# A change to a kernel

A Trainium2 kernel in Tile. Each change is traced through the code before it is run; then its result is given, and at the end why.

## The inputs

From the reference program:

~~~python
D_MODEL = 1024
BATCH = 1
SEQ = 2048
DEPTH = 1
D_MIX = D_MODEL
HEAD_DIM = 64
ATTN_WIDTH = D_MIX // 2
ATTN_HEADS = ATTN_WIDTH // HEAD_DIM
CONV_DIM = D_MIX - ATTN_WIDTH
CONV_GROUPS = 8
CONV_K = 3
D_FF = 2816
BLOCK_Q = 128
EPS = 1e-6
N_MOD = 6
IN_SPLITS = (ATTN_WIDTH, 2 * ATTN_WIDTH, 3 * ATTN_WIDTH, 3 * ATTN_WIDTH + ATTN_HEADS,
             3 * ATTN_WIDTH + ATTN_HEADS + CONV_DIM, 3 * ATTN_WIDTH + ATTN_HEADS + 2 * CONV_DIM)
D_IN = 3 * ATTN_WIDTH + ATTN_HEADS + 3 * CONV_DIM
kernel_name = "hymba_fox_shortconv_convffn_adaln"
_drawn_inputs = setup_inputs
def setup_inputs(seed: int = 0) -> dict:
    key = jax.random.key(seed)
    ks = jax.random.split(key, 16)
    f32 = jnp.float32
    nrm = lambda k, shape, std: jax.random.normal(k, shape, f32) * std
    return {
        "x": nrm(ks[0], (BATCH, SEQ, D_MODEL), 1.0),
        "c": nrm(ks[1], (BATCH, D_MODEL), 1.0),
        "w_ada": nrm(ks[2], (DEPTH, D_MODEL, N_MOD * D_MODEL), 0.5 * D_MODEL ** -0.5),
        "b_ada": nrm(ks[3], (DEPTH, N_MOD * D_MODEL), 0.02),
        "norm1_g": 1.0 + nrm(ks[4], (DEPTH, D_MODEL), 0.02),
        "w_in": nrm(ks[5], (DEPTH, D_MODEL, D_IN), D_MODEL ** -0.5),
        "b_forget": jax.random.uniform(ks[6], (DEPTH, ATTN_HEADS), f32, 1.0, 4.0),
        "q_norm_g": 1.0 + nrm(ks[7], (DEPTH, HEAD_DIM), 0.02),
        "k_norm_g": 1.0 + nrm(ks[8], (DEPTH, HEAD_DIM), 0.02),
        "conv_mix_w": nrm(ks[9], (DEPTH, CONV_K, CONV_DIM), CONV_K ** -0.5),
        "w_out": nrm(ks[10], (DEPTH, D_MIX, D_MODEL), D_MIX ** -0.5),
        "norm2_g": 1.0 + nrm(ks[11], (DEPTH, D_MODEL), 0.02),
        "w_up": nrm(ks[12], (DEPTH, D_MODEL, 2 * D_FF), D_MODEL ** -0.5),
        "ffn_conv_w": nrm(ks[13], (DEPTH, CONV_K, 2 * D_FF), CONV_K ** -0.5),
        "w_down": nrm(ks[14], (DEPTH, D_FF, D_MODEL), D_FF ** -0.5),
    }
def setup_inputs(seed=0):
    import zlib
    import numpy as np
    out = dict(_drawn_inputs(seed))
    spreads = {}
    factors = {'norm1_g': 6.038,
     'q_norm_g': 200.0,
     'k_norm_g': 200.0,
     'norm2_g': 63.172,
     'b_forget': 57.136}
    for name, (base, spread) in spreads.items():
        noise = np.random.default_rng([zlib.crc32(name.encode()), seed]).standard_normal(out[name].shape)
        drawn = base * np.exp(spread * noise) if base else spread * noise
        out[name] = __import__('jax').numpy.asarray(drawn.astype(out[name].dtype))
    for name, factor in factors.items():
        out[name] = (out[name] * factor).astype(out[name].dtype)
    return out
~~~

## The kernel

This version passes the check below. Parts that the changes do not touch are left out, as marked.

~~~python
from contextlib import ExitStack
from itertools import chain
import concourse.bass as bass
import concourse.tile as tile
from concourse import mybir
from concourse.masks import make_identity
from concourse._compat import with_exitstack
F32 = mybir.dt.float32
F32R = mybir.dt.float32r
F16 = mybir.dt.float16
BF16 = mybir.dt.bfloat16
I32 = mybir.dt.int32
AF = mybir.ActivationFunctionType
ALU = mybir.AluOpType
AX = mybir.AxisListType
PSUM = bass.MemoryType.PSUM
DRAM = bass.MemoryType.DRAM
P = 128
S = 2048
D = 1024
H = 8
DH = 64
AW = 512
CD = 512
DFF = 2816
NT = S // P
KD = D // P
NPAIR = DFF // P
EPS = 1e-6
# ... lines 30 to 36 left out
HS = 1.0
LINES = 528
NTEMP = 7
# ... lines 40 to 59 left out
):
    nc = tc.nc
    V, A, G, T = nc.vector, nc.scalar, nc.gpsimd, nc.tensor
    x, c, out = x[0], c[0:1], out[0]
    w_ada, b_ada, w_in, w_out, w_up, w_down = w_ada[0], b_ada[0:1], w_in[0], w_out[0], w_up[0], w_down[0]
    b_forget, ffn_conv_w, conv_mix_w = b_forget[0:1], ffn_conv_w[0], conv_mix_w[0]
    const = ctx.enter_context(tc.tile_pool(name="const", bufs=1))
    edge = ctx.enter_context(tc.tile_pool(name="edge", bufs=1, side="right"))
    edge.tile([P, 120], F32, name="edge")
    dram = ctx.enter_context(tc.tile_pool(name="dram", bufs=1, space=DRAM))
    q_hi = dram.tile([P, 4, S], F16, name="q_hi")
    q_lo = dram.tile([P, 4, S], F16, name="q_lo")
    k_hi = dram.tile([P, 4, S], F16, name="k_hi")
    k_lo = dram.tile([P, 4, S], F16, name="k_lo")
# ... lines 74 to 78 left out
    x1_sc = [dram.tile([P, D], F32, name=f"x1_sc{i}") for i in range(NT)]
    y_sc = [dram.tile([P, S], F32, name=f"y_sc{i}") for i in range(NPAIR)]
    ident = const.tile([P, P], F32, name="ident")
# ... lines 82 to 84 left out
    ones = const.tile([P, P], F32, name="ones")
# ... lines 86 to 88 left out
    G.affine_select(out=maskb, in_=maskb, pattern=[[-1, P]], compare_op=ALU.is_ge, fill=NEG, base=0, channel_multiplier=1)
# ... lines 90 to 94 left out
    a2 = const.tile([P, KD], F32, name="a2")
    sh2 = const.tile([P, KD], F32, name="sh2")
    cact = const.tile([P, KD], F32, name="cact")
    gq = const.tile([P, 2], F32, name="gq")
    qk = cst[:, 96:102]
    rg = cst[:, 104:112]
    gates = const.tile([P, 2 * D], F32, name="gates")
# ... lines 102 to 105 left out
    vmax = const.tile([P, NT], F32, name="vmax")
    vs = const.tile([P, 1], F32, name="vs")
    vi = const.tile([P, 1], F32, name="vi")
    def rsqrt_steps(pool, v, n, tag):
        b = pool.tile([P, 16], I32, tag=tag + "b", name=tag + "b")[:, 0:n]
        y = pool.tile([P, 16], F32, tag=tag + "y", name=tag + "y")[:, 0:n]
        t = pool.tile([P, 16], F32, tag=tag + "t", name=tag + "t")[:, 0:n]
        yield V.tensor_scalar(b, v.bitcast(I32), 1, None, op0=ALU.logical_shift_right)
        yield V.tensor_scalar(y.bitcast(I32), b, -1.0, 1597463007.0, op0=ALU.mult, op1=ALU.add)
        yield V.tensor_scalar(v, v, -0.5, None, op0=ALU.mult)
        for it in range(3):
            yield V.tensor_tensor(t, y, y, op=ALU.mult)
            yield V.tensor_tensor(t, t, v, op=ALU.mult)
            yield V.scalar_tensor_tensor(v if it == 2 else y, t, 1.5, y, op0=ALU.add, op1=ALU.mult)
    def rsqrt(*args):
        for _ in rsqrt_steps(*args):
            pass
    def pool_copy(dst, src):
        G.tensor_scalar(dst, src, 1.0, 0.0, op0=ALU.mult, op1=ALU.add)
    K = tc.keep_in_program_order
    def mm3(acc, ah, al, bh, bl, first, last, pin=True):
        for a, b, st, sp in ((ah, bh, first, False), (ah, bl, False, False), (al, bh, False, last)):
            ins = T.matmul(acc, lhsT=a, rhs=b, start=st, stop=sp)
            if pin:
                K(ins)
    st = ExitStack()
    end = ctx.enter_context(ExitStack())
    with ExitStack() as ph:
        hap = tc.tile_pool(name="ha", bufs=1, side="right")
        ha = hap.__enter__()
        wpool = ph.enter_context(tc.tile_pool(name="wpool", bufs=8))
        ps_t = ph.enter_context(tc.tile_pool(name="ps_t", bufs=2, space=PSUM))
        ps_m = ph.enter_context(tc.tile_pool(name="ps_m", bufs=6, space=PSUM))
# ... lines 139 to 146 left out
        def w_slice(src, shape):
            raw = wpool.tile(shape, F32, tag="wr", name="wr", bufs=4)
            nc.sync.dma_start(raw, src)
            return w_split(raw, shape)
        def w_split(raw, shape, eng=V):
            hi, lo = [
# ... lines 153 to 158 left out
        with ExitStack() as pa:
# ... lines 160 to 167 left out
            rows = lambda v: v.rearrange("a (r k) -> (a r) k", k=P)
# ... lines 169 to 172 left out
            def load_x(ch):
                for i in range(4 * ch, 4 * ch + 4):
                    x_t.append((wap_pool if ch == 1 else ap).tile([P, D], F32, tag="x", name="x_t", bufs=4))
# ... lines 176 to 189 left out
            def modulation(j, other=()):
# ... lines 191 to 198 left out
                raw = wap_pool.tile([P, LINES], F32, tag="wvr", name="wvr", bufs=4)[:, 0 : AW + H]
                nc.sync.dma_start(raw, w_in[j * P : (j + 1) * P, 2 * AW : 3 * AW + H])
                acc = [wap_pool.tile([P, 2 * P], F32, tag=f"mo{e}", name="acc", bufs=2) for e in range(2)]
# ... lines 202 to 219 left out
                K(A.activation(
                    a1[:, j : j + 1], pmod[:, 1:2], AF.Identity,
                    bias=bg[:, j : j + 1], scale=cst[:, 48 + j : 49 + j],
                ))
                wv.append(w_split(raw, [P, AW + H], V if j % 2 else G))
            def normalize(ch):
                ss = ap.tile([P, 16], F32, tag="ss", name="ss", bufs=2)[:, 0:4]
                for t in range(4):
                    i = ch * 4 + t
                    junk = ap.tile([P, D], BF16, tag="junk", name="junk")
# ... lines 230 to 242 left out
                hf32 = ap.tile([P, 512], F32, tag="hf", name="hf32", bufs=2)
# ... lines 244 to 257 left out
            early = [[ps_m.tile([P, 512], F32, tag="mm", name="pv") for _ in range(2)] for _ in range(3)]
# ... lines 259 to 283 left out
            for ch in range(4):
# ... lines 285 to 291 left out
                for t in range(4):
# ... lines 293 to 297 left out
                    else:
                        pv = [ps_m.tile([P, 512], F32, tag="mm", name="pv") for _ in range(2)]
                        for k in range(KD):
                            value_products(pv, ch, t, k)
                            first = {3: 1, 6: 2, 11: 3}
# ... lines 303 to 326 left out
        bp = ph.enter_context(tc.tile_pool(name="bp", bufs=2))
# ... lines 328 to 333 left out
        V.tensor_tensor(e_, e_, f2, op=ALU.max)
        A.activation(e_, e_, AF.Exp, scale=-1.0)
        V.tensor_scalar(s_, e_, 2.0, None, op0=ALU.add)
        V.reciprocal(s_, s_)
        V.tensor_tensor(s_, s_, e_, op=ALU.mult)
        V.tensor_tensor(e_, s_, s_, op=ALU.mult)
# ... lines 340 to 342 left out
        V.scalar_tensor_tensor(p_, p_, 1.0, s_, op0=ALU.add, op1=ALU.mult)
        V.tensor_scalar(e_, f2, 0.0, None, op0=ALU.min)
        V.scalar_tensor_tensor(f2, p_, -2.0, e_, op0=ALU.mult, op1=ALU.add)
        tri = bp.tile(n, F32, tag="p_", name="tri", bufs=1)
        G.affine_select(out=tri, in_=ones, pattern=[[1, P]], compare_op=ALU.is_ge, fill=0.0, base=0, channel_multiplier=-1)
# ... lines 348 to 360 left out
        def running_sum():
# ... lines 362 to 364 left out
        def running_offset():
# ... lines 366 to 372 left out
        gm = bp.tile([2, 2], F32, name="gm", bufs=1)
        def largest_gains():
# ... lines 375 to 378 left out
        def gain_scales():
# ... lines 380 to 392 left out
        def largest_value():
# ... lines 394 to 398 left out
        def value_scale():
# ... lines 400 to 407 left out
        def value_tile(i):
            vt = bp.tile([P, AW], F32, tag="tf", name="vt")
            nc.sync.dma_start(vt, v_sc[i * P : (i + 1) * P, :])
            def split():
                vo = bp.tile([P, H, P], F16, tag="th", name="vo")
                v3 = vt.rearrange("p (h d) -> p h d", d=DH)
                A.activation(vo[:, :, 0:DH], v3, AF.Copy, scale=vs)
                V.scalar_tensor_tensor(vo[:, :, DH:P], v3, vs, vo[:, :, 0:DH], op0=ALU.mult, op1=ALU.subtract)
                nc.sync.dma_start(
                    v16_sc[:, i * P : (i + 1) * P, :, :].rearrange("r p a d -> p r a d"),
                    vo.rearrange("p (r a) d -> p r a d", a=2),
                )
            return split
        splits = []
        def value_tiles(i):
            if splits:
# ... lines 424 to 430 stand in the diff
                for j in range(4):
                    K(T.transpose(
                        pt[:, j * P : (j + 1) * P], qn[:, 2 * j : 2 * j + 2, :].rearrange("p h d -> p (h d)"), ident
                    ))
                tf = bp.tile([P, 512], F32, tag="tf", name="tf")
                th = bp.tile([P, 512], F16, tag="th", name="th")
                tl = bp.tile([P, 512], F16, tag="tl", name="tl")
                A.activation(tf, pt, AF.Copy, scale=gain)
                pool_copy(th, tf)
                V.tensor_tensor(tl, tf, th, op=ALU.subtract)
                for dst, src in ((dst_hi, th), (dst_lo, tl)):
                    nc.sync.dma_start(dst[:, :, i * P : (i + 1) * P], src.rearrange("p (j n) -> p j n", j=4))
            normed = []
            for i in range(NT):
                ch, t = divmod(i, 4)
                acc = ps_m.tile([P, 512], F32, tag="mm", name="acc")
# ... lines 447 to 453 stand in the diff
                a3 = acc.rearrange("p (h d) -> p h d", d=DH)
                sq = bp.tile([P, 512], F32, tag="z", name="sq")
                A.activation(sq, acc, AF.Square)
                r = bp.tile([P, 16], F32, tag="r", name="r")[:, 0:H]
                V.tensor_reduce(r, sq.rearrange("p (h d) -> p h d", d=DH), axis=AX.X, op=ALU.add)
                V.tensor_scalar(r, r, 1.0 / DH, EPS, op0=ALU.mult, op1=ALU.add)
                rsqrt(bp, r, H, "rq")
                qn = bp.tile([P, H, DH], F32, tag="qn", name="qn")
                V.tensor_tensor(qn, a3, r.unsqueeze(2).broadcast_to([P, H, DH]), op=ALU.mult)
                normed.append((i, qn))
                if i in hooks:
# ... lines 465 to 471 stand in the diff
                    value_tiles(NT)
            return finish_last
        def modulate(m):
            col, q = ((3, 0), (4, 1), (2, 2), (5, 3))[m // 4][0] * D, m % 4
            acc = bp.tile([P, 256], F32, tag="mo", name="mo", bufs=2)
            for k in range(KD):
                wm = bp.tile([P, 256], F32, tag="wm", name="wm")
                nc.sync.dma_start(wm, w_ada[k * P : (k + 1) * P, col + q * 256 : col + (q + 1) * 256])
                if k == 0:
                    V.tensor_scalar(acc, wm, cact[:, 0:1], None, op0=ALU.mult)
                else:
                    V.scalar_tensor_tensor(acc, wm, cact[:, k : k + 1], acc, op0=ALU.mult, op1=ALU.add)
# ... lines 484 to 497 left out
            def rows():
# ... lines 499 to 504 left out
        def piece():
            if pieces:
                pieces.pop(0)()
            if taken[1] < 16:
                pieces.append(modulate(taken[1]))
# ... lines 510 to 513 left out
        def magnitudes():
            while up_tiles:
                n, t = up_tiles.pop(0)
                K(A.activation(t, t, AF.Abs, accum_out=l1[:, n : n + 1]))
                seen[0] = n + 1
# ... lines 519 to 525 stand in the diff
            t, u = [bp.tile([P, KD], F32, tag=n, name="abs", bufs=1) for n in ("p_", "s_")]
            for src, dst in ((a2, t), (sh2, u)):
                V.tensor_scalar(dst, src, -1.0, None, op0=ALU.mult)
                V.tensor_tensor(dst, dst, src, op=ALU.max)
            V.scalar_tensor_tensor(t, t, 32.0, u, op0=ALU.mult, op1=ALU.add)
            V.tensor_reduce(m[:, 0:1], t, axis=AX.X, op=ALU.max)
            V.tensor_reduce(m[:, 1:2], l1, axis=AX.X, op=ALU.max)
            yield
            pt = ps_t.tile([P, 512], F32, tag="tr", name="pt")
            K(T.transpose(pt[0:2, 0:P], m, ident))
            V.tensor_reduce(gm[:, 0:1], pt[0:2, 0:P], axis=AX.X, op=ALU.max)
            V.tensor_scalar(gm, ident[0:2, 0:2], gm[:, 0:1], None, op0=ALU.mult)
            yield
            pt = ps_t.tile([P, 512], F32, tag="tr", name="pt")
            K(T.matmul(pt[:, 0:2], lhsT=ones[0:2, :], rhs=gm, start=True, stop=True))
            r = rg[:, 0:2]
            V.tensor_scalar(r, pt[:, 0:2], 2.0**-40, 2.0**60, op0=ALU.max, op1=ALU.min)
            V.tensor_scalar(r.bitcast(I32), r.bitcast(I32), 0x7F800000, None, op0=ALU.bitwise_and)
            V.reciprocal(r, r)
            V.tensor_scalar(r.bitcast(I32), r.bitcast(I32), 0x7F800000, None, op0=ALU.bitwise_and)
            V.tensor_scalar(r, r, 4096.0, None, op0=ALU.mult)
            V.tensor_tensor(rg[:, 2:3], r[:, 0:1], r[:, 1:2], op=ALU.mult)
            V.reciprocal(rg[:, 3:4], rg[:, 2:3])
            V.tensor_scalar(a2, a2, r[:, 0:1], None, op0=ALU.mult)
# ... lines 550 to 557 stand in the diff
            tiles, steps = [], []
            load = lambda *a: steps.append(lambda: nc.sync.dma_start(*a))
            for tag, srcs in (("kh", (k_hi,)), ("qs", (q_hi, q_lo)), ("kl", (k_lo,))):
                t = sp.tile([P, S], F16, tag=tag, name=tag)
                for n, src in enumerate(srcs):
                    load(t[n * DH : (n + 1) * DH, :], src[r0:r1, pr, :])
                tiles.append(t)
            t = sp.tile([P, S], F32, tag="nf", name="nf")
            load(t, nf_sc[h].partition_broadcast(P))
            for k in (tiles[0], tiles[2]):
                steps.append(lambda k=k: K(G.tensor_scalar(k[DH:P, :], k[0:DH, :], 1.0, 0.0, op0=ALU.mult, op1=ALU.add)))
            return (*tiles, t), steps
        for j in range(4):
# ... lines 571 to 580 left out
            for ch in range(4):
                if j == 3 and ch == 2:
                    hap.__exit__(None, None, None)
                    sp = st.enter_context(tc.tile_pool(name="sp", bufs=2, side="right"))
                    head, steps = load_head(0)
                    for step in steps:
                        step()
                pr = {}
                for name in ("x", "c", "b"):
                    pr[name] = ps_m.tile([P, 512], F32, tag="mm", name="pr")
                    for k in range(KD):
                        wh, wl = w[name][k // 4]
                        mm3(pr[name], wh[:, k % 4, :], wl[:, k % 4, :], h_hi[k][ch], h_lo[k][ch], k == 0, k == KD - 1)
                        if (j, ch, k) == (0, 0, MID) and name in "xc":
                            last_q()
                    if j < 3:
                        magnitudes()
                z = bp.tile([P, LINES], F32, tag="z", name="z")[:, 0:514]
                if ch == 0:
                    G.memset(z[:, 0:2], 0.0)
                else:
                    G.tensor_copy(z[:, 0:2], zp[:, 512:514])
                A.activation(z[:, 2:514], pr["x"], AF.Copy)
                V.tensor_tensor(z[:, 2:514], z[:, 2:514], pr["c"], op=ALU.mult)
                zp = z
                if j or ch:
                    piece()
                if (j, ch) == (3, 0):
                    scales = up_scales()
                elif j == 3:
                    next(scales)
                bt = bp.tile([P, 512], F32, tag="qn", name="bt")
                A.activation(bt, pr["b"], AF.Copy)
                y = bp.tile([P, 512], F32, tag="tf", name="y")
                cw = [cst[:, 72 + 4 * m + j : 73 + 4 * m + j] for m in range(3)]
                G.tensor_scalar(y, z[:, 0:512], cw[0], None, op0=ALU.mult)
# ... lines 617 to 625 stand in the diff
        return (
            fq.tile([P, 1024], F32R, tag="hi", name="hi", bufs=4),
            fq.tile([P, 1024], F32R, tag="lo", name="lo", bufs=4),
# ... lines 629 to 705 stand in the diff
        ps_s = st.enter_context(tc.tile_pool(name="ps_s", bufs=4, space=PSUM, side="right"))
        ps_x = ph.enter_context(tc.tile_pool(name="ps_x", bufs=3, space=PSUM))
        ps_o = ph.enter_context(tc.tile_pool(name="ps_o", bufs=1, space=PSUM))
        def load_values(pr):
            v16 = cp.tile([P, NT, 2, P], F16, tag="v16", name="v16")
# ... lines 711 to 717 left out
        for h in range(H):
            for u in range(NT // 2):
                rows = [], []
# ... lines 721 to 727 left out
        def product(g):
            if len(products) > g:
                return
            while len(products) < min(g + GROUP, len(chunks)):
                h, u, _, i, c0, cw, last = chunks[len(products)]
# ... lines 733 to 741 left out
        def scores(un):
# ... lines 743 to 748 left out
            while taken[0] < len(chunks) and chunks[taken[0]][:2] == (un["h"], un["u"]):
                _, _, p, i, c0, cw, last = chunks[taken[0]]
# ... lines 751 to 765 left out
        def weights(un):
# ... lines 767 to 769 left out
            for p, (_, n, b0) in enumerate(un["parts"]):
                cols = s_t[:, b0 * P : (b0 + n) * P]
# ... lines 772 to 808 left out
        def values(un):
# ... lines 810 to 827 left out
            o = un["at"][:, NT - 1 - u : u - 1 if u else None : 2 * u + 1 - NT, (h % 2) * DH : (h % 2 + 1) * DH]
            K(V.tensor_tensor(o, po2, un["l"].unsqueeze(2).broadcast_to([P, 2, DH]), op=ALU.mult))
        def store(at, pr, chs):
            for ch in chs:
                pt = ps_x.tile([P, 512], F32, tag="x", name="pt")
                for t in range(4):
                    K(T.transpose(pt[:, t * P : (t + 1) * P], at[:, ch * 4 + t, :], ident))
                tm = cp.tile([P, 512], F32, tag="tm", name="tm", bufs=2)
                K(A.activation(tm, pt, AF.Copy, scale=vi))
                nc.sync.dma_start(m_at[pr][:, ch * 512 : (ch + 1) * 512], tm)
# ... lines 838 to 843 stand in the diff
            run = []
            if h < H:
                if u == 0:
                    steps = []
                    if h + 1 < H:
                        heads[h + 1], steps = load_head(h + 1)
                    if h % 2 == 0:
                        if h:
                            v16.append(load_values(h // 2))
                        at = cp.tile([P, NT, P], F32, tag="at", name="at")
                elif h + 1 < H:
                    steps[u - 1]()
                units.append({"h": h, "u": u, "at": at})
            for back, stage in ((1, weights), (0, scores), (2, turn), (4, values)):
                if 0 <= s - back < H * nu:
# ... lines 859 to 870 stand in the diff
                ps_d = end.enter_context(tc.tile_pool(name="ps_d", bufs=4, space=PSUM, side="right"))
            n = 0
            while run or n < 3:
                run = [g for g in run if next(g, 1) is None]
# ... lines 875 to 886 stand in the diff
    with ExitStack() as ph:
        fp = ph.enter_context(tc.tile_pool(name="fp", bufs=1))
        ps_u = ph.enter_context(tc.tile_pool(name="ps_u", bufs=3, space=PSUM))
        ps_n = ph.enter_context(tc.tile_pool(name="ps_n", bufs=1, space=PSUM))
        def temp():
            return fp.tile([P, 512], F32, tag="t2", name="t2", bufs=NTEMP)
# ... lines 893 to 944 stand in the diff
                        operand(name, k, columns(Q, 4 * n + k))
                        yield
                    continue
                b1 = columns(Q, k)
                yield
# ... lines 950 to 961 stand in the diff
        sub = lambda o, a, b: K(V.tensor_tensor(o, a, b, op=ALU.subtract))
        def high(raw, hi):
            K(A.activation(hi, raw, AF.Copy))
        def low(raw, hi, lo):
# ... lines 966 to 973 stand in the diff
                nc.sync.dma_start(
                    raw.rearrange("p (k n) -> p k n", n=P), w_up[:, ct * P : (ct + 1) * P].rearrange("(k p) n -> p k n", p=P)
                )
            (a11, a12), (a21, a22) = [[raw[:, 0:512], raw[:, 512:1024]] for raw in raws]
            pa, pb, pc, pd = [up_pair() for _ in range(4)]
            for raw in raws[::-1]:
                K(A.activation(raw, raw, AF.Copy, scale=rg[:, 1:2]))
            ops = [*halves(pa), *halves(pb), *halves(pc), halves(pd)[0]]
            s1 = temp()
            yield ops
            add(s1, a21, a22)
            sub(a21, a11, a21)
            yield
            high(raws[0], pa[0])
            yield
            low(raws[0], *pa)
            sub(a11, s1, a11)
            sub(a12, a12, a11)
            high(s1, ops[6][0])
            low(s1, *ops[6])
            yield
            high(raws[0], pb[0])
            yield
            low(raws[0], *pb)
            yield
            high(raws[1], pc[0])
            yield
            low(raws[1], *pc)
            yield
        ready = {}
        def first_weights():
            wts = up_weights(0)
            ready["ops"] = next(wts)
            ready["wts"] = wts
# ... lines 1008 to 1032 stand in the diff
                for k in range(4):
                    c = slice(k * P, (k + 1) * P)
                    bh, bl = bt[name, k]
                    for a, b, st, sp in (
                        (ah[:, c], bh, first and k == 0, False), (ah[:, c], bl, False, False), (al[:, c], bh, False, k == 3)
                    ):
                        K(T.matmul(acc, lhsT=a, rhs=b, start=st, stop=sp, skip_group_check=True))
            def keep_halo(u, ct):
                if hv == 0:
                    K(A.activation(halo[:, ct, :], u[:, 1024:1026], AF.Copy))
            def tap(u, ct):
                y = wide_temp()[:, 0:1024]
# ... lines 1045 to 1049 left out
            def finish(i, p1, Y, gate, val, yg):
# ... lines 1051 to 1053 left out
                yv = tap(val, NPAIR + i)
                keep_halo(val, NPAIR + i)
                K(A.activation(yg, yg, AF.Silu))
                taps(yv, val, NPAIR + i)
                yield
                K(V.tensor_tensor(yv, yg, yv, op=ALU.mult))
                nc.sync.dma_start(y_sc[i][:, hv * 1024 : (hv + 1) * 1024], yv)
                yield
            wts, ops = ready.pop("wts"), ready.pop("ops")
            last = None
# ... lines 1064 to 1070 stand in the diff
                if last:
# ... lines 1072 to 1078 stand in the diff
                if last:
                    next(last)
                gate, val = wide_temp(), wide_temp()
                for u, ct in ((gate, i), (val, NPAIR + i)):
                    K(A.activation(u[:, 0:2], halo[:, ct, :], AF.Copy))
                product(Y, os2, "t2", True)
                u2 = temp()
                add(u2, p1, Y)
                next(wts)
                if last:
                    next(last)
# ... lines 1090 to 1094 left out
                p5 = temp()
                K(A.activation(p5, Z, AF.Copy))
                product(Y, os3, "t3", False)
                u3 = temp()
                add(u3, p1, Y)
                add(val[:, 514:1026], u3, p5)
                product(Z, os4, "b22", False)
                next(wts)
                add(gate[:, 514:1026], u2, Z)
                yg = tap(gate, i)
                keep_halo(gate, i)
# ... lines 1106 to 1151 stand in the diff
def kernel(**inputs):
    import numpy as _np
    import concourse.bacc as _bacc
    import concourse.tile as _tile
    from concourse import mybir as _mybir
    from concourse.bass_utils import run_bass_kernel_spmd as _run
    nc = _bacc.Bacc("TRN2", target_bir_lowering=False, num_devices=1)
    arrays, args = {}, []
    for name in _INS:
        a = _np.ascontiguousarray(inputs[name])
        arrays[f"in_{name}_dram"] = a
        args.append(nc.dram_tensor(f"in_{name}_dram", a.shape, _mybir.dt.from_np(a.dtype), kind="ExternalInput").ap())
    for i, (shape, dtype) in enumerate(_OUTS):
        dt = _mybir.dt.from_np(_np.dtype(dtype))
        args.append(nc.dram_tensor(f"out_{i}_dram", shape, dt, kind="ExternalOutput").ap())
# ... lines 1167 to 1170 left out
~~~

## The check

Each version is built for the chip and then run in the instruction-level simulator with its race detector on. The run must end, and the outputs must be finite and agree with the reference within bounds. A version can fail by a data race, a semaphore race, a deadlock, NaN or inf, wrong values, a read of memory that it has not written, or a refusal by the build. The simulator fills memory that was never written with NaN and refuses most reads of bytes that still belong to an earlier tile. Tile gives a tile its slot at its first write; tiles of one tag take their slots in the order in which the code first writes them, while other ready work may be reordered; a deadlock over slots is found when the kernel is built.

## Change 1, to the kernel above

~~~diff
--- before.py
+++ after.py
@@ -424,7 +424,7 @@
                 splits.pop()()
             if i < NT:
                 splits.append(value_tile(i))
-        def project(col, gain, dst_hi, dst_lo, hooks):
+        def project(col, gain, dst_hi, dst_lo, hooks, lull):
             w = [w_slice(w_in[k * P : (k + 1) * P, col : col + AW], [P, AW]) for k in range(KD)]
             def finish(i, qn):
                 pt = ps_t.tile([P, 512], F32, tag="tr", name="pt")
@@ -447,7 +447,7 @@
                 for k in range(KD):
                     ah, al = h_hi[k][ch][:, t * P : (t + 1) * P], h_lo[k][ch][:, t * P : (t + 1) * P]
                     mm3(acc, ah, al, w[k][0], w[k][1], k == 0, k == KD - 1)
-                    if k == 3:
+                    if k == 3 and lull[0] <= i < lull[1]:
                         magnitudes()
                     if k == MID and len(normed) == 2:
                         finish(*normed.pop(0))
@@ -465,7 +465,8 @@
                     hooks[i]()
                 if col == 0:
                     value_tiles(i)
-                magnitudes()
+                if lull[0] <= i < lull[1]:
+                    magnitudes()
             def finish_last():
                 finish(*normed.pop(0))
                 if col == 0 and not normed:
@@ -519,7 +520,7 @@
             for n in range(seen[0], min(seen[0] + 1, 88)):
                 t = bp.tile([P, 512], F32, tag="wx", name="wx", bufs=1)
                 k, i = divmod(n, 11)
-                K(nc.scalar.dma_start(t, w_up[k * P : (k + 1) * P, i * 512 : (i + 1) * 512]))
+                K(nc.sync.dma_start(t, w_up[k * P : (k + 1) * P, i * 512 : (i + 1) * 512]))
                 up_tiles.append((n, t))
         def up_scales():
             m = bp.tile([P, 2], F32, name="m", bufs=1)
@@ -550,8 +551,8 @@
             V.tensor_scalar(sh2, sh2, r[:, 0:1], None, op0=ALU.mult)
             V.tensor_scalar(fcw, fcw, rg[:, 3:4], None, op0=ALU.mult)
             yield
-        last_k = project(AW, gq[:, 1:2], k_hi, k_lo, {0: largest_gains, 1: gain_scales, 3: running_sum, 5: running_offset, 7: largest_value, 9: value_scale})
-        last_q = project(0, gq[:, 0:1], q_hi, q_lo, {0: last_k, 1: last_k, 3: piece, 6: piece, 9: piece, 12: piece, 15: piece})
+        last_k = project(AW, gq[:, 1:2], k_hi, k_lo, {0: largest_gains, 1: gain_scales, 3: running_sum, 5: running_offset, 7: largest_value, 9: value_scale}, (0, 13))
+        last_q = project(0, gq[:, 0:1], q_hi, q_lo, {0: last_k, 1: last_k, 3: piece, 6: piece, 9: piece, 12: piece, 15: piece}, (2, 15))
         def load_head(h):
             pr, r0 = h // 2, (h % 2) * DH
             r1 = r0 + DH
@@ -617,9 +618,11 @@
                 V.scalar_tensor_tensor(y, z[:, 1:513], cw[1], y, op0=ALU.mult, op1=ALU.add)
                 V.scalar_tensor_tensor(y, z[:, 2:514], cw[2], y, op0=ALU.mult, op1=ALU.add)
                 V.tensor_tensor(y, y, bt, op=ALU.mult)
+                V.tensor_reduce(vmax[:, 4 * j + ch : 4 * j + ch + 1], y, axis=AX.X, op=ALU.max, apply_absolute_value=True)
                 nc.scalar.dma_start(m_cv[j][:, ch * 512 : (ch + 1) * 512], y)
     fb = end.enter_context(tc.tile_pool(name="fb", bufs=1))
-    fb.tile([P, 32], F32, name="rim")
+    rim = fb.tile([P, 32], F32, name="rim")
+    sums, om, osc, oinv = rim[:, 0:16], rim[:, 16:18], rim[:, 18:20], rim[:, 20:21]
     def raw_tile():
         return fq.tile([P, 1024], F32, tag="raw", name="raw", bufs=4)
     def pair_tiles():
@@ -629,77 +632,88 @@
         )
     def halves(tiles):
         return [[t[:, n * 512 : (n + 1) * 512] for t in tiles] for n in range(2)]
-    def split(raw, hi, lo):
-        A.activation(hi, raw, AF.Copy, scale=HS)
-        V.tensor_tensor(lo, raw, hi.bitcast(F32), op=ALU.subtract)
-        return hi, lo
     order = (4, 5, 6, 7, 0, 1, 2, 3)
-    wo, kept, src = {}, {}, {}
+    wo, kept, src, wp, mp = {}, {}, {}, {}, {}
     def load_out(n):
         hf, k = n // 8, order[n % 8]
         n0 = hf * 512
         wo[k, hf] = t = fb.tile([P, 512], F32, tag=f"wo{k}{hf}", name="wo")
         K(nc.sync.dma_start(t, w_out[k * P : (k + 1) * P, n0 : n0 + 512]))
-        return lambda: K(G.tensor_tensor(t, t, gates[:, n0 : n0 + 512], op=ALU.mult))
-    def load_mixed(Q, k):
-        cols = slice(Q * 512, (Q + 1) * 512)
+        if n == 0:
+            wo["junk"] = fb.tile([P, 1024], BF16, tag="src7", name="junk")
+        return (
+            lambda: K(G.tensor_tensor(t, t, gates[:, n0 : n0 + 512], op=ALU.mult)),
+            lambda: K(A.activation(wo["junk"][:, 0:512], t, AF.Abs, accum_out=sums[:, n : n + 1])),
+        )
+    def out_scales(pool):
+        K(V.tensor_reduce(om[:, 0:1], vmax, axis=AX.X, op=ALU.max))
+        K(V.scalar_tensor_tensor(om[:, 0:1], vi, 32768.0, om[:, 0:1], op0=ALU.mult, op1=ALU.max))
+        K(V.tensor_reduce(om[:, 1:2], sums, axis=AX.X, op=ALU.max))
+        yield
+        gm = rim[0:2, 22:24]
+        pt = pool.tile([P, 512], F32, tag="x", name="pt")
+        K(T.transpose(pt[0:2, 0:P], om, ident))
+        K(V.tensor_reduce(gm[:, 0:1], pt[0:2, 0:P], axis=AX.X, op=ALU.max))
+        K(V.tensor_scalar(gm, ident[0:2, 0:2], gm[:, 0:1], None, op0=ALU.mult))
+        yield
+        pt = pool.tile([P, 512], F32, tag="x", name="pt")
+        K(T.matmul(pt[:, 0:2], lhsT=ones[0:2, :], rhs=gm, start=True, stop=True))
+        bits = osc.bitcast(I32)
+        K(V.tensor_scalar(osc, pt[:, 0:2], 2.0**-40, 2.0**60, op0=ALU.max, op1=ALU.min))
+        K(V.tensor_scalar(bits, bits, 0x7F800000, None, op0=ALU.bitwise_and))
+        K(V.reciprocal(osc, osc))
+        K(V.tensor_scalar(bits, bits, 0x7F800000, None, op0=ALU.bitwise_and))
+        K(V.tensor_scalar(osc, osc, 16384.0, None, op0=ALU.mult))
+        K(V.tensor_tensor(oinv, osc[:, 0:1], osc[:, 1:2], op=ALU.mult))
+        K(V.reciprocal(oinv, oinv))
+        yield
+    def load_mixed(Q, i):
+        k, cols = order[i], slice(Q * 512, (Q + 1) * 512)
+        src[Q, k] = fb.tile([P, 512], F32, tag=f"src{i}", name="src")
         K(nc.sync.dma_start(src[Q, k], m_at[k][:, cols] if k < 4 else m_cv[k - 4][:, cols]))
-    def places(Q):
-        for i, k in enumerate(order):
-            if Q == 0:
-                src[Q, k] = fb.tile([P, 512], F32, tag=f"src{i}", name="src")
-            elif Q == 1:
-                src[Q, k] = fp.tile([P, 512], F32, tag=f"t{1 + i // 4}{i % 4}", name="src")
-            elif i % 2 == 0:
-                raw = raw_tile()
-                for j in range(2):
-                    src[Q, order[i + j]] = raw[:, j * 512 : (j + 1) * 512]
-    def mixed(Q, side=iter(()), at=()):
-        rows = [slice((Q * 4 + t) * P, (Q * 4 + t + 1) * P) for t in range(4)]
-        n = 0
-        if Q:
-            places(Q)
+    def scaled_pair(tile, raw, scale):
+        hi, lo = tile[:, 0:512], tile[:, 512:1024]
+        K(A.activation(hi, raw, AF.Copy, scale=scale))
+        K(V.scalar_tensor_tensor(lo, raw, scale, hi, op0=ALU.mult, op1=ALU.subtract))
+        return hi, lo
+    def prepare(Q, hf, i):
+        k = order[i]
         if Q == 0:
-            kept[0] = [raw_tile() for _ in range(4)]
-        elif Q == 1:
-            kept[1] = [wide_temp()[:, 0:D] for _ in range(4)]
-        for hf in range(2):
-            n0 = hf * 512
-            acc = [ps_d.tile([P, 512], F32, tag="d", name="acc") for _ in range(4)]
-            ops = []
-            for k in order:
-                if hf == 0 and (Q or k == 3):
-                    load_mixed(Q, k)
-                (mh, ml), (wh, wl) = halves(pair_tiles())
-                split(wo[k, hf], wh, wl)
-                split(src[Q, k], mh, ml)
-                ops.append((mh, ml, wh, wl))
-                for t in () if k == 2 else range(4):
-                    for o in ops:
-                        a, b = [m[:, t * P : (t + 1) * P] for m in o[:2]]
-                        mm3(acc[t], a, b, *o[2:], k == 4, o is ops[-1] and k == 3)
-                if k != 2:
-                    ops = []
-                n += 1
-                for _ in range(at.count(n)):
-                    next(side, None)
-                if Q < 2 and n == (2, 4)[Q]:
-                    for xp, r in zip(kept[Q], rows):
-                        K(nc.sync.dma_start(xp, x[r, :]))
-                if Q >= 2 and k == 0:
-                    kept[Q] = [temp() for _ in range(4)]
-                    for xp, r in zip(kept[Q], rows):
-                        K(nc.sync.dma_start(xp, x[r, n0 : n0 + 512]))
-                yield
-            for t in range(4):
-                xp = kept[Q][t]
-                if Q < 2:
-                    xp = xp[:, n0 : n0 + 512]
-                V.tensor_tensor(xp, acc[t], xp, op=ALU.add)
-                if Q >= 2:
-                    G.dma_start(x1_sc[Q * 4 + t][:, n0 : n0 + 512], xp)
-                elif hf:
-                    G.dma_start(x1_sc[Q * 4 + t], kept[Q][t])
+            if i % 2 == 0:
+                wp["two"] = fq.tile([P, 2048], F16, tag=("hi", "lo")[hf], name="wp", bufs=4)
+            n0 = i % 2 * 1024
+            wp[k, hf] = scaled_pair(wp["two"][:, n0 : n0 + 1024], wo[k, hf], osc[:, 1:2])
+        if hf == 0:
+            mp[Q, k] = scaled_pair(fb.tile([P, 1024], F16, tag=f"wo{k}{Q % 2}", name="mp"), src[Q, k], osc[:, 0:1])
+            if Q < 3:
+                load_mixed(Q + 1, i)
+    def mixed():
+        todo = [(Q, hf, i) for Q in range(4) for hf in range(2) for i in range(8)]
+        ready = 0
+        for n, (Q, hf, i) in enumerate(todo):
+            n0, k = hf * 512, order[i]
+            rows = [slice((Q * 4 + t) * P, (Q * 4 + t + 1) * P) for t in range(4)]
+            while ready < min(n + 3, 64):
+                prepare(*todo[ready])
+                ready += 1
+            if hf == 0 and i == 2:
+                kept[Q] = [wide_temp()[:, 0:D] if Q == 1 else raw_tile() for _ in range(4)]
+                for xp, r in zip(kept[Q], rows):
+                    K(nc.sync.dma_start(xp, x[r, :]))
+            if i == 0:
+                acc = [ps_d.tile([P, 512], F32, tag="d", name="acc") for _ in range(4)]
+            if i != 6:
+                for t in range(4):
+                    for e in (i,) if i < 7 else (6, 7):
+                        a, b = [m[:, t * P : (t + 1) * P] for m in mp[Q, order[e]]]
+                        mm3(acc[t], a, b, *wp[order[e], hf], e == 0, e == 7)
+            if i == 7:
+                for t in range(4):
+                    xp = kept[Q][t][:, n0 : n0 + 512]
+                    K(V.scalar_tensor_tensor(xp, acc[t], oinv, xp, op0=ALU.mult, op1=ALU.add))
+                    if hf:
+                        G.dma_start(x1_sc[Q * 4 + t], kept[Q][t])
+            yield
     with ExitStack() as ph:
         cs = ph.enter_context(tc.tile_pool(name="cs", bufs=6))
         cp = ph.enter_context(tc.tile_pool(name="cp", bufs=2))
@@ -838,6 +852,7 @@
                 yield
         units = []
         slow = []
+        gated = []
         nu = NT // 2
         for s in range(H * nu + 8):
             h, u = divmod(s, nu)
@@ -859,12 +874,12 @@
                     run.append(stage(units[s - back]))
             if s >= 16 and s % 16 in (0, 4):
                 slow.append(store(units[s - 5]["at"], (s - 16) // 16, (0, 3) if s % 16 == 0 else (1, 2)))
-            if s % 4 == 0 and s < H * nu:
-                gated = load_out(s // 4)
-            if s == (H - 1) * nu:
-                places(0)
+            if s % 2 == 0 and 28 <= s < 60:
+                gated.append(load_out((s - 28) // 2))
             if (H - 1) * nu <= s < H * nu - 1:
-                load_mixed(0, order[s - (H - 1) * nu])
+                load_mixed(0, s - (H - 1) * nu)
+            if s == 61:
+                slow.append(out_scales(ps_x))
             if s == H * nu:
                 st.close()
                 fq = end.enter_context(tc.tile_pool(name="fq", bufs=2, side="right"))
@@ -875,12 +890,15 @@
                 n += 1
                 if n == 3:
                     slow = [g for g in slow if next(g, 1) is None]
-            if s % 4 == 2 and s < H * nu:
-                gated()
+            if 28 <= s < 60 and s % 2:
+                gated[-1][0]()
+            if 30 <= s <= 60 and s % 2 == 0:
+                gated[(s - 30) // 2][1]()
             if s == H * nu:
-                first = mixed(0)
+                load_mixed(0, 7)
+                mix = mixed()
             if s >= H * nu:
-                next(first)
+                next(mix)
         for g in slow:
             for _ in g:
                 pass
@@ -893,52 +911,53 @@
         def wide_temp():
             return fp.tile([P, 1040], F32, tag="w4", name="w4", bufs=5)[:, 0:1026]
         def add_gated(acc, gate, src, dst):
-            xp = temp()
-            nc.sync.dma_start(xp, src)
             g = temp()
-            V.tensor_tensor(g, acc, gate, op=ALU.mult)
-            V.tensor_tensor(xp, xp, g, op=ALU.add)
-            nc.sync.dma_start(dst, xp)
+            K(V.tensor_tensor(g, acc, gate, op=ALU.mult))
+            K(V.tensor_tensor(src, src, g, op=ALU.add))
+            nc.sync.dma_start(dst, src)
         bt = {}
         def operand(name, k, raw):
             both = fp.tile([P, 1024], F16, tag=f"{name}{k}", name=name)
             bt[name, k] = hi, lo = both[:, 0:512], both[:, 512:1024]
-            A.activation(hi, raw, AF.Copy)
-            V.tensor_tensor(lo, raw, hi, op=ALU.subtract)
-        diff = lambda o, a, b: V.tensor_tensor(o, a, b, op=ALU.subtract)
+            K(A.activation(hi, raw, AF.Copy))
+            K(V.tensor_tensor(lo, raw, hi, op=ALU.subtract))
+        diff = lambda o, a, b: K(V.tensor_tensor(o, a, b, op=ALU.subtract))
         xn = {}
         def columns(Q, k):
             pt = ps_n.tile([P, 512], F32, tag="n", name="pt")
             for t in range(4):
                 K(T.transpose(pt[:, t * P : (t + 1) * P], xn[Q][t][:, k * P : (k + 1) * P], ident))
             h = temp()
-            A.activation(h, pt, AF.Identity, bias=sh2[:, k : k + 1], scale=a2[:, k : k + 1])
+            K(A.activation(h, pt, AF.Identity, bias=sh2[:, k : k + 1], scale=a2[:, k : k + 1]))
             return h
         def last_operands(Q, k):
             b21, t2 = bt["b21", k], bt["t2", k]
             t4 = temp()
             diff(t4, b21[0], t2[0])
             diff(t4, t4, t2[1])
-            V.tensor_tensor(t4, t4, b21[1], op=ALU.add)
+            K(V.tensor_tensor(t4, t4, b21[1], op=ALU.add))
             operand("t4", k, t4)
         def norm2(Q):
             if Q == 0:
                 fp.tile([P, 96], F32, name="rim2")
             ss = fp.tile([P, 16], F32, tag="ss", name="ss", bufs=2)[:, 0:4]
             xn[Q] = kept[Q] if Q < 2 else [wide_temp()[:, 0:D] for _ in range(4)]
+            if Q >= 2:
+                for t in range(4):
+                    K(nc.sync.dma_start(xn[Q][t], x1_sc[Q * 4 + t]))
+                yield
             for t in range(4):
-                if Q >= 2:
-                    nc.sync.dma_start(xn[Q][t], x1_sc[Q * 4 + t])
                 junk = fp.tile([P, D], BF16, tag="t2", name="junk", bufs=NTEMP)
-                A.activation(junk, xn[Q][t], AF.Square, accum_out=ss[:, t : t + 1])
-            V.tensor_scalar(ss, ss, 1.0 / D, EPS, op0=ALU.mult, op1=ALU.add)
-            rsqrt(fp, ss, 4, "r")
+                K(A.activation(junk, xn[Q][t], AF.Square, accum_out=ss[:, t : t + 1]))
+                if t % 2:
+                    yield
+            K(V.tensor_scalar(ss, ss, 1.0 / D, EPS, op0=ALU.mult, op1=ALU.add))
+            for ins in rsqrt_steps(fp, ss, 4, "r"):
+                K(ins)
             for t in range(4):
-                if Q < 2:
-                    G.tensor_scalar(xn[Q][t], xn[Q][t], ss[:, t : t + 1], 0.0, op0=ALU.mult, op1=ALU.add)
-                else:
-                    V.tensor_scalar(xn[Q][t], xn[Q][t], ss[:, t : t + 1], None, op0=ALU.mult)
-            yield
+                K(V.tensor_scalar(xn[Q][t], xn[Q][t], ss[:, t : t + 1], None, op0=ALU.mult))
+                if t % 2:
+                    yield
             for k in range(4):
                 if Q % 2 == 0:
                     for n, name in enumerate(("b11", "b21")):
@@ -950,12 +969,15 @@
                 b2, t3 = columns(Q, 4 + k), temp()
                 operand("b22", k, b2)
                 diff(t3, b2, b1)
+                yield
                 for e in bt["b11", k]:
                     diff(b1, b1, e)
                 operand("t1", k, b1)
+                yield
                 diff(b2, b2, b1)
                 operand("t2", k, b2)
                 operand("t3", k, t3)
+                yield
                 last_operands(Q, k)
                 yield
         add = lambda o, a, b: K(V.tensor_tensor(o, a, b, op=ALU.add))
@@ -966,8 +988,9 @@
             K(V.tensor_tensor(lo, raw, hi, op=ALU.subtract))
         used = [0]
         def up_pair():
+            n, j = divmod(used[0], 4)
             used[0] += 1
-            return [fb.tile([P, 1024], F16, tag=f"wo{order[(used[0] - 1) % 8]}{e}", name="pair") for e in range(2)]
+            return [fb.tile([P, 1024], F16, tag=f"wo{order[2 * j + e]}{n % 2}", name="pair") for e in range(2)]
         def up_weights(i):
             raws = [raw_tile() if i else fp.tile([P, 1024], F32, tag="first", name="raw", bufs=2) for _ in range(2)]
             for raw, ct in zip(raws, (i, NPAIR + i)):
@@ -1008,25 +1031,28 @@
             for _ in range(5):
                 next(wts)
                 yield
-        def first_pairs(Q):
-            raws = [load_pair(Q, 0, i) for i in range(3)]
-            yield
-            for i, raw in enumerate(raws):
-                ready[i] = split_pair(raw)
-                yield
-            while True:
-                yield
-        def load_pair(Q, hf, i):
+        def load_pair(n, i):
+            Q, hf = divmod(n, 2)
             raw = raw_tile()
-            nc.sync.dma_start(raw[:, 0:512], y_sc[i][:, Q * 512 : (Q + 1) * 512])
-            nc.sync.dma_start(raw[:, 512:1024], w_down[i * P : (i + 1) * P, hf * 512 : (hf + 1) * 512])
+            K(nc.sync.dma_start(raw[:, 0:512], y_sc[i][:, Q * 512 : (Q + 1) * 512]))
+            K(nc.sync.dma_start(raw[:, 512:1024], w_down[i * P : (i + 1) * P, hf * 512 : (hf + 1) * 512]))
             return raw
         def split_pair(raw):
             hi, lo = pair_tiles()
-            K(A.activation(hi, raw, AF.Copy, scale=HS))
+            K(A.activation(hi, raw, AF.Copy))
             K(V.tensor_tensor(lo, raw, hi.bitcast(F32), op=ALU.subtract))
             y, wd = halves((hi, lo))
             return (*y, *wd)
+        raws, pairs = {}, {}
+        def first_pairs(hv):
+            for i in range(3):
+                raws[4 * hv, i] = load_pair(4 * hv, i)
+            yield
+            for i in range(3):
+                pairs[4 * hv, i] = split_pair(raws.pop((4 * hv, i)))
+                yield
+            while True:
+                yield
         def up(hv):
             def product(acc, pair, name, first):
                 ah, al = pair
@@ -1064,7 +1090,7 @@
             for i in range(NPAIR):
                 o11, o12, os2, os4, os3, o22, os1 = ops
                 X, Y, Z = [
-                    (ps_d.tile([P, 512], F32, tag="d", name="acc") if i % 2 else ps_u.tile([P, 512], F32, tag="u", name="acc"))
+                    (ps_u.tile([P, 512], F32, tag="u", name="acc") if i % 2 else ps_d.tile([P, 512], F32, tag="d", name="acc"))
                     for _ in range(3)
                 ]
                 next(wts)
@@ -1072,7 +1098,7 @@
                     next(last)
                 next(wts)
                 product(X, o11, "b11", True)
-                wts = up_weights(i + 1) if i + 1 < NPAIR else first_pairs(2 * hv)
+                wts = up_weights(i + 1) if i + 1 < NPAIR else first_pairs(hv)
                 ops = next(wts)
                 p1 = temp()
                 K(A.activation(p1, X, AF.Copy))
@@ -1106,46 +1132,52 @@
                 next(wts)
                 product(Y, o22, "t4", False)
                 last = finish(i, p1, Y, gate, val, yg)
-            for _ in last:
+            return last
+        def down(hv, side):
+            todo = [(n, i) for n in range(4 * hv, 4 * hv + 4) for i in range(NPAIR)]
+            loaded = split = 3
+            for e, (n, i) in enumerate(todo):
+                Q, n0 = n // 2, n % 2 * 512
+                rows = [slice((Q * 4 + t) * P, (Q * 4 + t + 1) * P) for t in range(4)]
+                while split < min(e + 3, len(todo)):
+                    if loaded == split:
+                        raws[todo[loaded]] = load_pair(*todo[loaded])
+                        loaded += 1
+                    pairs[todo[split]] = split_pair(raws.pop(todo[split]))
+                    split += 1
+                while loaded < min(e + 6, len(todo)):
+                    raws[todo[loaded]] = load_pair(*todo[loaded])
+                    loaded += 1
+                if i == 0:
+                    acc = [ps_d.tile([P, 512], F32, tag="d", name="acc") for _ in range(4)]
+                if i == NPAIR - 3:
+                    xs = [temp() for _ in range(4)]
+                    for xp, r in zip(xs, rows):
+                        K(nc.sync.dma_start(xp, x1_sc[r.start // P][:, n0 : n0 + 512]))
+                if i != NPAIR - 2:
+                    for t in range(4):
+                        c = slice(t * P, (t + 1) * P)
+                        for j in (i,) if i < NPAIR - 1 else (i - 1, i):
+                            yh, yl, wh, wl = pairs[n, j]
+                            mm3(acc[t], yh[:, c], yl[:, c], wh, wl, j == 0, j == NPAIR - 1)
+                if e < 3 or e % 2 == 0:
+                    next(side, None)
+                if i == NPAIR - 1:
+                    for t in range(4):
+                        add_gated(acc[t], gates[:, D + n0 : D + n0 + 512], xs[t], out[rows[t], n0 : n0 + 512])
+            for _ in side:
                 pass
-        def down(Q, hf, side=iter(())):
-            n0 = hf * 512
-            acc = [ps_d.tile([P, 512], F32, tag="d", name="acc") for _ in range(4)]
-            w = [ready.pop(i, None) for i in range(NPAIR)]
-            order = [(i, t) for i in range(NPAIR - 2) for t in range(4)]
-            order += [(i, t) for t in range(4) for i in range(NPAIR - 2, NPAIR)]
-            for i, t in order:
-                if w[i] is None:
-                    w[i] = split_pair(load_pair(Q, hf, i))
-                if t == 0 and i >= NPAIR - 8:
-                    next(side, None)
-                yh, yl, wh, wl = w[i]
-                c = slice(t * P, (t + 1) * P)
-                mm3(acc[t], yh[:, c], yl[:, c], wh, wl, i == 0, i == NPAIR - 1, False)
-            for t in range(4):
-                r = Q * 4 + t
-                add_gated(
-                    acc[t], gates[:, D + n0 : D + n0 + 512], x1_sc[r][:, n0 : n0 + 512], out[r * P : (r + 1) * P, n0 : n0 + 512]
-                )
-        for _ in first:
-            pass
-        for _ in mixed(1, norm2(0), (1, *range(5, 13))):
-            pass
-        steps = chain(norm2(1), first_weights())
-        for _ in mixed(2, steps, (1, 4, 7, 10, 13, 16)):
-            pass
-        for _ in mixed(3, steps, (2, 5, 8, 12, 13, 14, 15, 15, 16)):
+        steps = {Q: norm2(Q) for Q in range(4)}
+        weights = first_weights()
+        early = chain(steps[0], (None for _ in range(4)), steps[1], weights)
+        for n, _ in enumerate(mix, 8):
+            if n >= 17:
+                next(early, None)
+        for _ in early:
             pass
         for hv in range(2):
-            up(hv)
-            for n in range(4):
-                steps = first_weights() if hv == 0 and n == 3 else iter(())
-                down(2 * hv + n // 2, n % 2, steps)
-                for _ in steps:
-                    pass
-                if hv == 0 and n < 2:
-                    for _ in norm2(2 + n):
-                        pass
+            last = up(hv)
+            down(hv, last if hv else chain(last, steps[2], steps[3], first_weights()))
 _INS = ["x", "c", "w_ada", "b_ada", "norm1_g", "w_in", "b_forget", "q_norm_g", "k_norm_g", "conv_mix_w", "w_out",
         "norm2_g", "w_up", "ffn_conv_w", "w_down"]
 _OUTS = [((1, 2048, 1024), "float32")]
~~~

### Trace

1. Hunks in order.
- `project` gains `lull`; `magnitudes()` is gated by `lull[0] <= i < lull[1]` at both call sites. This touches the count of `wx` tiles and `l1` columns.
- The `wx` load moves from `nc.scalar` to `nc.sync`.
- Call sites pass `(0, 13)` and `(2, 15)`.
- Conv loop: new `tensor_reduce` into `vmax[:, 4*j+ch]`.
- `rim` is sliced into `sums`, `om`, `osc`, `oinv`, and `gm` (columns 22:24).
- `load_out` adds an Abs pass into a `junk` tile of tag `src7`. New `out_scales` uses `ps_x` tag `x`.
- `load_mixed` allocates tags `src0..7`. New `scaled_pair`, `prepare` (`wp` on `fq` tags `hi`/`lo`, `mp` on tags `wo{k}{Q%2}`) and a single `mixed()`.
- The attention loop retimes `load_out`, the gated steps and `out_scales`.
- `add_gated`, `operand`, `norm2`: `K` pins, more yields, `G` replaced by `V`.
- `up_pair` gets a new tag map; `first_pairs`, `load_pair` and `down` are rewritten; X, Y, Z swap `ps_u` and `ps_d`; new driver loop.

2. Are all 88 columns of `l1` written before `up_scales` reads `l1`? Each call of `magnitudes()` first processes the pending tile (`seen[0] = n + 1`), then loads tile `seen[0]`. Call 1 only loads tile 0, and call c writes column c-2, so column 87 needs call 89.
- Before: 32 + 32 calls in `project`, plus `for name` (3) × `ch` (4) × `j < 3` (3) = 36, total 100.
- After: `(0, 13)` gives 13 × 2 = 26, `(2, 15)` gives 26, plus 36, total 88.
- Call 88 writes column 86 and loads tile 87 (k=7, i=10). No printed line calls `magnitudes()` again: at j=3 the guard `if j < 3` is false, and the first line of `up_scales` is the allocation of `m`.

3. The read. `scales = up_scales()` at (3,0); `next(scales)` at (3,1) runs `V.tensor_reduce(m[:, 1:2], l1, axis=AX.X, op=ALU.max)` over all of `l1`. The bound 88 = 8 × 11 matches `divmod(n, 11)`, so column 87 belongs to `l1`. The allocation of `l1` is in left-out lines, as are lines 510 to 513 and 571 to 580. On the printed lines `l1[:, 87]` has no writer. Its NaN fill enters `m[:, 1]`, the transpose, `gm`, then `rg[:, 1:2]`, `rg[:, 3:4]` and `fcw`. The count falls short by exactly one: a read of never-written bytes, independent of schedule.

4. `wx` on the sync queue, `bufs=1`, pinned by `K`. The load of tile n waits on the Abs of n-1, which precedes it in code, takes its data only from load n-1 and is pinned by `K` behind earlier work on its engine, so likely no cycle forms. Tile 87 is loaded but never read, and its release depends only on that DMA.

5. `vmax` reuse. Columns 4j+ch cover 0..15 = NT. The earlier reader is the hook `largest_value` at i=7 of the k projection, traced before the conv loop, so Tile draws the write-after-read edge. `out_scales` reads all 16 columns, all written.

6. `sums`. `load_out` runs at s=28..58, n=0..15. The gate step runs at s=29..59 on `gated[-1]`; Abs runs at s=30..60 on index 0..15, one step after its gate. `out_scales` is appended at s=61, after column 15. `junk` (BF16 × 1024 = 2 KiB, the size of `src`) is first written at s=30 and last at s=60. `load_mixed(0, 7)` at s=64 takes the `src7` slot only afterwards.

7. `out_scales` advances once per s, at `n == 3`: stages at s=61, 62, 63. `osc` and `oinv` are written at 63, and the first `prepare` runs at s=64. Each `pt` comes from `ps_x`, still open, and is read by V with one PSUM input. The matmul has `start=True`. `gm` on partitions 0:2, columns 22:24, overlaps no other slice.

8. `mp` slots. `mp[0,k]` takes tag `wo{k}0` in the same `prepare` that has just turned `wo[k,0]` into `wp[k,0]`, so the slot frees. `mp[1,k]` takes `wo{k}1`, whose last reader is `prepare(0,1,i)` at todo 8..15, before todo 16. `mp[2, order[0]]` is prepared at n=30 for todo 32; `mp[0]` was last read at n=15. `mp[3]` is first prepared at n=46, and `mp[1]` was last read at n=31. `src[Q+1,k]` is loaded right after `src[Q,k]` is read in the same tag. All close.

9. `wp`: four tiles on `hi` and four on `lo`, with `bufs=4`, F16 × 2048 = 4 KiB, equal to F32R × 1024. They live to n=63. The next `pair_tiles()` is in `first_pairs`, later. Groups open at `e == 0` and close at `e == 7`, with i=6 deferred into i=7.

10. Source of `load_mixed(0, 7)`: k=3 reads `m_at[3][:, 0:512]`. `store` of pair 3, chunks (0,3), is appended at s=64 and its first `next` runs in the `slow` step before the load is traced; one `next` covers chunk 0 with its DMA. Chunk 1 of pair 3 is traced at s=68, and `load_mixed(1, 7)` comes from todo 7 at n=5, s=69. Chunk 2 follows at s=69 and is needed at todo 23. Ordered.

11. `kept` and the driver. The s loop takes n=0..7, so `enumerate(mix, 8)` is aligned. `norm2(0)` has 13 yields at n=17..29, after `kept[0]` completes at n=15. `kept[2]` reuses the four `raw` slots at n=34, after the last `columns(0, 7)`. Four idle steps cover 30..33; `norm2(1)` starts at n=34, after `kept[1]` completes at n=31. It has 4 + 4 × 5 = 24 yields to n=57, then `first_weights`. `up_pair` pairs 0..3 use suffix 0; `mp[2]` ended at n=47. Whether the remaining yields reach a suffix-1 tag before n=63: `first_weights` only takes `up_weights(0)`, whose four `up_pair` calls all have n=0.

12. `down`. `first_pairs` fills `pairs[4hv, 0..2]`, matching `loaded = split = 3`. At e=0 the loads of i=3,4,5 are traced before `next(side)`; `last` is `finish` for i=21, whose `y_sc[21]` store is traced within the first side steps, long before load 21 at e=16. Pairs in flight: at e=21, pairs 20, 21, 22, 23 fill exactly four slots; pair 24 is split at e=22, after 20 is read. `raw` holds three. In the tail `first_weights` uses tag `first`. `norm2(2)` overwrites `bt` tags after `up(0)` has traced its products. `xs` takes 4 of 7 `t2` slots from i=19; `norm2(3)` needs `b1`, `b2`, `t3`, then `t4` after those are read, which is tight, with lines 950 to 961 partly bearing on it, but no certain cycle.

13. X, Y, Z at even i take three of four `ps_d` banks; `down` takes all four afterwards, once `finish(21)`, on `ps_u`, is independent of them. No bank is shared by live tiles.

14. Weighing. No build refusal or slot cycle follows from the printed lines; the `t2` pressure in step 12 is only possible. The shortfall in step 2 is certain on every schedule and comes early, in the conv phase: 88 calls write 87 columns, and the reduce over `l1` reads the unwritten column 87. The forecast is a read of never-written memory, with NaN in the scales as the second way it could surface.

Verdict before the run: it reads memory that it has not written, or goes out of bounds (chance of passing: 22 in 100).

### Result

The version deadlocked.

~~~text
DeadlockException: Deadlock detected!
Tile t2_19022 (needed by I-19023, InstTensorTensor from kernel.py::915) is waiting for a slot of tag 't2' (without tag= or offset=, a tile's tag is its name) of pool 'fp' (bufs=7); all of that tag's slots are held by t2_18943, t2_18952, t2_18953, t2_18954, t2_18955, t2_18984, t2_18986.
Tile acc_19045 (needed by I-19049, InstMatmult from kernel.py::128) is waiting for a slot of tag 'd' of pool 'ps_d' (bufs=4); all of that tag's slots are held by acc_18503, acc_18504, acc_18505, acc_18506.
If the tiles on a line above must be live at the same time, raise bufs= for their tag or give some of them another tag.
  line 1199, in kernel: with _tile.TileContext(nc) as tc:
~~~

## Trying a fix

The message's first tile, t2_19022, is `g` of `add_gated`, and seven others hold tag `t2`. Four are `xs`, taken at `i == NPAIR - 3` and read only by `add_gated`. The other three fit `b1`, `b2` and `t3` of `norm2(3)`: `b1` at e=40, before `xs` at e=41, and `b2` and `t3` at e=42 (likely, since `finish` is partly left out). No side step runs at e=43, so `g` is an eighth tile. The pinned uses that would free the others come after it. The second line follows: the next `acc` waits for the four old ones, which `add_gated` still has to read. The change set this off by loading `xs` early and running `norm2` beside `down`. The peak must fall to seven. Multiplying in place in `acc` needs no SBUF space and leaves the interleaving alone.

~~~diff
--- before.py
+++ after.py
@@ -912,7 +912,6 @@
             return fp.tile([P, 1040], F32, tag="w4", name="w4", bufs=5)[:, 0:1026]
         def add_gated(acc, gate, src, dst):
-            g = temp()
-            K(V.tensor_tensor(g, acc, gate, op=ALU.mult))
-            K(V.tensor_tensor(src, src, g, op=ALU.add))
+            K(V.tensor_tensor(acc, acc, gate, op=ALU.mult))
+            K(V.tensor_tensor(src, src, acc, op=ALU.add))
             nc.sync.dma_start(dst, src)
         bt = {}
~~~

With `g` gone, `down` holds at most four `xs` and three `norm2` tiles, which is exactly seven. Each Vector instruction still has one PSUM input, and the write to `acc` is F32 with the same arithmetic. The next group starts with `start=True`. No SBUF is added. The main risk is a hidden second fault: on the printed lines `l1` column 87 has no writer, though a left-out call of `magnitudes` could supply it. Chance of passing: 77 in 100.

The patched version read memory that it had not written, or went out of bounds.

~~~text
RuntimeError: Attempt to read data for sbuf tensor l1_1838 (id: 247) accessed memory that's potentially conflicting with
  - sm3_200 (line 165, id: 60)
~~~

### A second try, on top of the first

The build now ends, so the deadlock is gone and the shortfall of steps 2 and 3 of the trace shows. The message names `l1_1838`: a read of `l1` meets bytes that may still belong to `sm3_200`, an earlier tile. Recounted, `(0, 13)` and `(2, 15)` each give 13 × 2 calls of `magnitudes()`, and the conv loop gives 3 × 4 × 3 = 36, so 88. The first call only loads, so column 87 would need call 89, while `V.tensor_reduce(m[:, 1:2], l1, ...)` reads all columns. The narrowed `lull` ranges removed the spare calls. A repair has to supply one more Abs. Widening a range would do, but a call at the head of `up_scales` keeps both ranges and finishes the pending tile just before its reader.

~~~diff
--- before.py
+++ after.py
@@ -524,4 +524,5 @@
                 up_tiles.append((n, t))
         def up_scales():
+            magnitudes()
             m = bp.tile([P, 2], F32, name="m", bufs=1)
             t, u = [bp.tile([P, KD], F32, tag=n, name="abs", bufs=1) for n in ("p_", "s_")]
~~~

The added call pops tile 87, writes `l1[:, 87:88]` and sets `seen[0]` to 88, so `range(88, 88)` loads nothing more. It takes no new slot and waits only for a DMA issued in the j = 2 pass. The reduce follows it in the code, so Tile orders the two. What remains is a fault later in the run, in the rewritten out projection or `down`, whose values have not yet been compared. Chance of passing: 85 in 100.

The patched version passed the check.

The pass confirms the two patches together: the in-place product in `acc` keeps tag `t2` within seven tiles, and the added `magnitudes()` gives column 87 its writer. That one missing column was the whole shortfall is borne out too. The patch cures both faults. It leaves the interleaving of `down` and `norm2` as the change wrote it, though each `acc` is now also written by Vector and held for one more Vector instruction. That the three other holders are `b1`, `b2` and `t3` at the trips named rests partly on the left-out lines of `finish`; the message fits it, with one holder numbered before the four `xs` and two after them. Widening a `lull` range was another place. The patched version was not run on a chip.

## Why change 1 failed

A tile keeps its slot until its last use, and `K` keeps instructions in program order. So a write that needs a slot cannot wait for reads pinned behind it. `xs` is released by the output DMA at the end of `add_gated`, which comes behind the two instructions that use `g`, and the three `norm2(3)` tiles by reads traced after e=43.

Before the change, `xp` and `g` were taken inside `add_gated`, and `norm2` ran between `down` calls, so in the code every use of `xp` and `g` came before the next `t2` tile of `norm2`, and every use of the `norm2` tiles came before the next `down`.

The second fault has its own rule: a reduce over a whole tile needs every column written. Each call of `magnitudes()` finishes the tile that the call before it loaded, so 88 columns take 89 calls. The kernel before the change made 100. The first run after the deadlock was cured stopped on that read.

On a chip. The build stops while the instructions are being ordered, so no program exists and nothing reaches a chip.

The trace in hindsight. Step 12 reached the place and let it go: "`xs` takes 4 of 7 `t2` slots from i=19; `norm2(3)` needs `b1`, `b2`, `t3` ... tight ... but no certain cycle." It left out the temporary of `add_gated` and never mapped side steps onto e. The lines called "partly bearing", 950 to 961, were all printed in the diff, with their new yields.

Step 14 ranked the `l1` read first as coming "early", but a slot deadlock is found at build, before any read is simulated. Its claim that no slot cycle follows from the printed lines let the `t2` cycle pass. The count in steps 2 and 3 holds, and the first try's run bore it out. The NaN that steps 3 and 14 expected did not appear: the read met bytes of the earlier tile `sm3_200`, and the simulator refused it.

Step 11 miscounts: `norm2(0)` has 2 + 2 + 8 = 12 yields, not 13 (n=17..28), so the idle steps cover 29..32 and `norm2(1)` starts at n=33, still after `kept[1]` completes at n=31; its 24 yields end at n=56, not 57. Step 9 gives all `wp` tiles a life to n=63; the four on `hi` are last read at n=55.

To carry over. When a change interleaves two generators that draw on one pool tag, map each yield onto the host loop's trips and count the live tiles at every allocation against `bufs`, including temporaries taken inside helpers. A full tag whose releasing reads are pinned behind the waiting write stops the build, ahead of any fault met in simulation.
